# A change to a kernel

A Trainium2 kernel in raw Bass. Each change is traced through the code before it is run; then its result is given, and at the end why.

## The inputs

From the reference program:

~~~python
D_MODEL = 1024
BATCH = 1
SEQ = 512
DEPTH = 1
D_MIX = D_MODEL
D_A = D_MIX // 2
D_B = D_MIX - D_A
CHUNK = 128
H_A = 4
HD_A = D_A // H_A
H_B = 4
HD_B = D_B // H_B
CONV_W = 31
D_FF = 4 * D_MODEL
IN_COLS = 2 * D_A + 2 * D_B
EPS = 1e-6
HEAD_DIM = 64
DSA_HEADS = 8
DIFF_HEADS = 4
DIFF_DIM = 64
IDX_HEADS = 8
IDX_DIM = 64
TOPK_MAX = 256
D_FF_2 = 4 * D_MODEL
ROPE_THETA = 10000.0
Q_BLOCK = 128
NEG = -1e30
DSA_W = DSA_HEADS * HEAD_DIM
DIFF_W = DIFF_HEADS * 2 * DIFF_DIM
MIX_W = DSA_W + DIFF_W
IN_SIZES = (DSA_W, DSA_W, DSA_W,
            IDX_HEADS * IDX_DIM, IDX_DIM, IDX_HEADS,
            DIFF_W, DIFF_W, DIFF_W)
IN_COLS_2 = int(sum(IN_SIZES))
SPLIT_POINTS = tuple(int(v) for v in np.cumsum(IN_SIZES)[:-1])
f32 = jnp.float32
_drawn_inputs = setup_inputs
def setup_inputs(seed=0):
    out = dict(first_inputs(seed))
    for name, value in second_inputs(seed + 1).items():
        if name != "x":
            out[name + "_2"] = value
    return out
def setup_inputs(seed=0):
    import zlib
    import numpy as np
    out = dict(_drawn_inputs(seed))
    spreads = {}
    factors = {'sgu_ln_g': 9.54,
     'sgu_ln_b': 23.607,
     'conv_ln_b': 3.391,
     'g_post_mix_2': 3.989,
     'g_pre_mlp_2': 12.617,
     'g_post_mlp_2': 45.136,
     'g_diff_sub_2': 12.129,
     'lambda_q1_2': 43.528,
     'lambda_k1_2': 200.0,
     'lambda_q2_2': 2.781,
     'sgu_b': 3.059}
    for name, (base, spread) in spreads.items():
        noise = np.random.default_rng([zlib.crc32(name.encode()), seed]).standard_normal(out[name].shape)
        drawn = base * np.exp(spread * noise) if base else spread * noise
        out[name] = __import__('jax').numpy.asarray(drawn.astype(out[name].dtype))
    for name, factor in factors.items():
        out[name] = (out[name] * factor).astype(out[name].dtype)
    return out
~~~

## The kernel

This version passes the check below. Parts that the changes do not touch are left out, as marked.

~~~python
from contextlib import ExitStack
import math
import numpy as np
import concourse.bass as bass
from concourse import mybir
F32 = mybir.dt.float32
F32R = mybir.dt.float32r
ALU = mybir.AluOpType
ACT = mybir.ActivationFunctionType
P = 128
D = 1024
S = 512
KT = D // P
TB = S // P
FF = 4 * D
FT = FF // P
FH = FT // 2
TAPS = 31
PAD = TAPS - 1
HEADS = 8
HD = 64
TOPK = 128
DIFF_HEADS = 4
EPS = 1e-6
NEG = -1e30
TAKEN = -3e38
LAM_INIT = 0.8 - 0.6 * math.exp(0.0)
IDX_SCALE = (8 ** -0.5) * (64 ** -0.5)
ATT_SCALE = 64 ** -0.5
SLOTS = 4
POOL_TILES = 2
C_GLU = 0
C_V = C_GLU + 8
C_U = C_V + 4
C_OUT1 = C_U + 4
C_FF1 = C_OUT1 + 8
C_IDXK = C_FF1 + 4 * FH
C_QI = C_IDXK + 1
C_QD = C_QI + 4
C_KD = C_QD + 4
C_VD = C_KD + 4
C_VA = C_VD + 4
C_QA = C_VA + 4
C_KA = C_QA + 4
C_OUT2 = C_KA + 4
C_FF2 = C_OUT2 + 8
CHUNKS = C_FF2 + 4 * FH
E_V, E_U, E_OUT1 = 8, 12, 16
E_FF1 = E_OUT1 + 16
E_P2 = E_FF1 + 2 * FH
E_VD = E_P2 + 13
E_VA = E_VD + 4
E_QA = E_VA + 4
E_OUT2 = E_QA + 8
E_FF2 = E_OUT2 + 16
DIFF_TILES = DIFF_HEADS * TB
TILES = DIFF_TILES + HEADS * TB
FILL_FROM = 21
SPREAD_AT = {11: 0, 12: 1, 19: 2, 21: 3}
HIGH_AT = {18: 0, 19: 1, 20: 2, 22: 3}
OUT2_BANKS = (0, 6, 2, 3)
STEPS_AFTER = (2, 1, 1, 1, 1, 1, 1, 1)
def pieces_at(n):
    if n < FILL_FROM:
        return range(0)
    doubled = (24, 28, 32, 36)
    first = n - FILL_FROM + sum(d < n for d in doubled)
    return range(first, first + 1 + (n in doubled))
def tile_of(n):
    if n < DIFF_TILES:
        return True, n // TB, n % TB
    return False, (n - DIFF_TILES) // TB, n % TB
def score_tile(n):
    return 2 * n if n < DIFF_TILES else DIFF_TILES + n
COLS = {}
# ... lines 76 to 81 left out
NCOLS = _at
ROW_LNG, ROW_LNB, ROW_BS, ROW_LAM = 0, S, 2 * S, 3 * S
NROWS = 3 * S + 4 * HD
def build(nc, a):
    ctx = ExitStack()
    with ctx:
        place = [nc.sbuf_base + (-nc.sbuf_base) % 64]
        def size(shape):
            return 4 * int(np.prod(shape[1:]))
        def at(name, shape, dt, offset):
            return nc.alloc_sbuf_tensor_at(name, shape, dt, offset=offset)
        def sb(name, shape, dt=F32):
            offset = place[0]
            place[0] += size(shape) + (-size(shape)) % 32
            return at(name, shape, dt, offset)
        def sem(name):
            return ctx.enter_context(nc.semaphore(name))
# ... lines 99 to 109 left out
        ones = sb("ones", [P, P])
        center = sb("center", [P, P])
        mask = sb("mask", [P, S])
        inv = sb("inv", [P, 2])
# ... lines 114 to 116 left out
        ss = sb("ss", [P, S])
        sq = [sb(f"sq{i}", [P, S]) for i in range(2)]
        diag = sb("diag", [P, TB, P])
        sd = sb("sd", [P, 8])
        rn = sb("rn", [P, 8])
# ... lines 122 to 166 left out
        bank = [ctx.enter_context(nc.psum_tensor(f"bank{i}", [P, S], F32)) for i in range(8)]
        NB = bank[7]
# ... lines 169 to 176 left out
        sums_done, sd_ready, diag_ready, bc_done, bc_used = (
            sem("sums_done"), sem("sd_ready"), sem("diag_ready"), sem("bc_done"), sem("bc_used"))
        xh_ready, xl_ready, sq_ready, sq_added = sem("xh_ready"), sem("xl_ready"), sem("sq_ready"), sem("sq_added")
        evacuated, down_out = sem("evacuated"), sem("down_out")
# ... lines 181 to 206 left out
        def col(name, k, n=1):
            return cols[:, COLS[name] + k:COLS[name] + k + n]
        block = ctx.enter_context(nc.Block())
        @block.sync
        def _(sp):
            stream = a["wstream"]
            for k in range(KT):
                for c in {0: (0,), 2: (1,), 7: (2,)}.get(k, ()):
                    sp.dma_start(raw[c][:], stream[c]).then_inc(raw_loaded[c], 16)
                sp.dma_start(x[:, k], a["xT"][k]).then_inc(x_loaded[k], 16)
            sp.dma_start(raw[3][:], stream[3]).then_inc(raw_loaded[3], 16)
            with sp.Fori(1, CHUNKS // SLOTS) as i:
                for c in range(SLOTS):
                    sp.wait_ge(split_ready, i * SLOTS + (c - SLOTS + 1))
                    sp.dma_start(raw[c][:], stream[bass.ds(i * SLOTS + c, 1), :, :].rearrange("a p n -> (a p) n")
                                 ).then_inc(raw_loaded[c], 16)
            for n in range(CHUNKS // SLOTS * SLOTS, CHUNKS):
                sp.wait_ge(split_ready, n - SLOTS + 1)
                sp.dma_start(raw[n % SLOTS][:], stream[n]).then_inc(raw_loaded[n % SLOTS], 16)
            vector_tiles = KT - POOL_TILES
            for k in range(vector_tiles):
                sp.wait_ge(result_step, 2 * (k - k % 2) + 3 + k % 2)
                sp.dma_start(a["out"][k], x[:, k]).then_inc(stored, 16)
                if k % 3 == 2:
                    j = k // 3
                    sp.wait_ge(pool_result, 2 * j + 2)
                    sp.dma_start(a["out"][vector_tiles + j], x[:, vector_tiles + j]).then_inc(stored, 16)
            sp.wait_ge(stored, 16 * KT)
        @block.gpsimd
        def _(pool):
            nc.gpsimd.memset(ident[:], 0.0).then_inc(consts_ready, 1)
            nc.gpsimd.memset(mask[:], 0.0).then_inc(consts_ready, 1)
            nc.gpsimd.memset(center[:], -1.0 / P).then_inc(consts_ready, 1)
            pool.wait_ge(consts_ready, 3)
# ... lines 241 to 244 left out
            nc.gpsimd.affine_select(out=mask[:, S - P:], in_=mask[:, S - P:], compare_op=ALU.is_ge, fill=NEG,
                                    base=0, pattern=[[-1, P]], channel_multiplier=1).then_inc(consts_ready, 1)
            nc.gpsimd.memset(ones[:], 1.0).then_inc(consts_ready, 1)
            nc.gpsimd.memset(inv[:, 0:1], 1.0 / D).then_inc(consts_ready, 1)
            nc.gpsimd.memset(inv[:, 1:2], 1.0 / P).then_inc(consts_ready, 1)
            nc.gpsimd.memset(eps[:], EPS).then_inc(consts_ready, 1)
            nc.gpsimd.memset(gpad[:, :, 0:PAD], 0.0).then_inc(consts_ready, 1)
            def high(c):
                nc.gpsimd.tensor_scalar(wh[c][:], raw[c][:], 1.0, 1.0, ALU.mult, ALU.mult).then_inc(high_ready, 1)
            def low(c):
                nc.gpsimd.tensor_tensor(wl[c][:], raw[c][:], wh[c][:].bitcast(F32), ALU.subtract
                                        ).then_inc(split_ready, 1)
# ... lines 257 to 273 left out
            nc.gpsimd.affine_select(out=sguw[:], in_=sguw[:], compare_op=ALU.is_ge, fill=0.0, base=0,
                                    pattern=[[0, 4], [1, P]], channel_multiplier=-1).then_inc(sguw_masked, 1)
            def split_rounds(first, last):
                with pool.Fori(first, last) as i:
                    for c in range(SLOTS):
                        pool.wait_ge(raw_loaded[c], i * 16 + 16)
                        pool.wait_ge(chunk_done, i * SLOTS + (c - SLOTS + 1))
                        pool.sem_inc(slot_open, 1)
                        high(c)
                        pool.wait_ge(high_ready, i * SLOTS + (c + 1))
                        low(c)
            def split_chunk(n):
                pool.wait_ge(raw_loaded[n % SLOTS], 16 * (n // SLOTS + 1))
                pool.wait_ge(chunk_done, n - SLOTS + 1)
                high(n % SLOTS)
                pool.wait_ge(high_ready, n + 1)
                low(n % SLOTS)
            def glu(j):
                pool.wait_ge(sig_ready, j + 1)
                pool.wait_ge(glu_ready, j)
                nc.gpsimd.tensor_tensor(gpad[:, j, PAD:], gpad[:, j, PAD:], tmb[j][:], ALU.mult).then_inc(glu_ready, 1)
            def head_low(h):
                pool.wait_ge(mixb_high, h + 1)
                nc.gpsimd.tensor_tensor(ul[:, 4 + h], tmb[2 + h % 2][:], uh[:, 4 + h].bitcast(F32), ALU.subtract
                                        ).then_inc(mixb_low, 1)
            def v_shift():
                for t in range(TB):
                    pool.wait_ge(v_gained, t + 1)
                    nc.gpsimd.tensor_tensor(vg[:, t], vg[:, t], rows[:, ROW_LNB:ROW_LNB + S], ALU.add
                                            ).then_inc(v_done, 1)
# ... lines 304 to 319 left out
            split_rounds(last_round + 1, C_FF2 // SLOTS + 1)
            pool.wait_ge(bc_used, 13)
            pool.wait_ge(ym_gained, KT)
            pool.wait_ge(y_scaled, 1)
# ... lines 324 to 326 left out
            for n in range(CHUNKS // SLOTS * SLOTS, CHUNKS):
                split_chunk(n)
            pool.wait_ge(bc_used, 15)
            for j in range(POOL_TILES):
                k = KT - POOL_TILES + j
# ... lines 332 to 335 left out
        def _(pe):
            mm = nc.tensor.matmul
            def three(out, wh_, wl_, mh, ml, start, stop):
                mm(out, wh_, mh, start=start, stop=False)
                mm(out, wh_, ml, start=False, stop=False)
                return mm(out, wl_, mh, start=False, stop=stop)
            def chunk_transposed(s, out, mh, ml, operand=None, tiles0=0, start=True, stop=True, halfway=None):
                for k in range(8):
                    if operand is not None:
                        pe.wait_ge(operand[0], operand[1] + k + 1)
                    ks = slice(k * P, k * P + P)
                    last = three(out, wh[s][:, ks], wl[s][:, ks], mh[:, tiles0 + k], ml[:, tiles0 + k],
                                 start and k == 0, stop and k == 7)
                    if k == 3 and halfway is not None:
                        halfway()
                last.then_inc(chunk_done, 1)
            def group_natural(n0, b0, before, between=()):
                for j in range(4):
                    s = (n0 + j) % SLOTS
                    pe.wait_ge(split_ready, n0 + j + 1)
                    for t in range(TB):
# ... lines 357 to 366 left out
                        if j == 3 and t < 3:
                            last.then_inc(natural_done, 1)
                    last.then_inc(chunk_done, 1)
                    for stage in between[j:j + 1]:
                        stage()
            def several(n0, banks, operand, norm_at, norm, evacuated_before=None, lag=0):
                for turn in range(8 + lag * (len(banks) - 1)):
                    if turn == norm_at:
                        norm()
                    for c, b in enumerate(banks):
                        k = turn - lag * c
                        if not 0 <= k < 8:
                            continue
                        s = (n0 + c) % SLOTS
                        ks = slice(k * P, k * P + P)
                        pe.wait_ge(operand[0], operand[1] + k + 1)
                        if n0 + c == 0 and k == 0:
                            pe.wait_ge(half_split, 1)
                        if k == (4 if n0 + c == 0 else 0):
                            pe.wait_ge(split_ready, n0 + c + 1)
                        if k == 0 and evacuated_before is not None:
                            pe.wait_ge(evacuated, evacuated_before + c + 1)
                        last = three(bank[b][:], wh[s][:, ks], wl[s][:, ks], xh[:, k], xl[:, k], k == 0, k == 7)
                        if k == 7:
                            last.then_inc(chunk_done, 1)
            def norm_sums(i, src, which, ready, count, src2=None, at=0):
                if i >= 1 and at == 0:
                    pe.wait_ge(bc_used, i)
                pe.wait_ge(ready, count)
                for t in range(TB):
                    last = mm(NB[:, at + t:at + t + 1], src[:, t * P:t * P + P], inv[:, which:which + 1], start=True, stop=True)
                if src2 is not None:
                    for t in range(TB):
                        last = mm(NB[:, 4 + t:5 + t], src2[:, t * P:t * P + P], inv[:, which:which + 1],
                                  start=True, stop=True)
                last.then_inc(sums_done, 1)
            def norm_spread(i):
                pe.wait_ge(diag_ready, i + 1)
                mm(NB[:], ones[:], diag[:].rearrange("p a b -> p (a b)"), start=True, stop=True).then_inc(bc_done, 1)
            def conv_center(h):
                if h:
                    pe.wait_ge(cm_ready, h)
                pe.wait_ge(conv_step, (h + 1) * TAPS)
                mm(bank[4][:], center[:], conv_a[:, h % 2], start=True, stop=False)
                mm(bank[4][:], center[:], conv_o[:, h % 2], start=False, stop=True).then_inc(centered, 1)
            def mix_tokens(h):
                if h == 0:
                    pe.wait_ge(sguw_masked, 1)
                    pe.wait_ge(v_done, TB)
                if h >= 2:
                    pe.wait_ge(mix_used, h - 1)
                out = bank[5 + h % 2]
                for c in range(TB):
                    mm(out[:, c * P:c * P + P], vg[:, c, h * P:h * P + P], sguw[:, h], start=True, stop=False)
                    last = mm(out[:, c * P:c * P + P], ones[0:1, :], rows[0:1, ROW_BS + h * P:ROW_BS + h * P + P],
                              start=False, stop=True)
                last.then_inc(mixed, 1)
            pe.wait_ge(consts_ready, 11)
            several(C_GLU, (0, 1), (xl_ready, 0), 8, lambda: norm_sums(0, ss, 0, sq_added, KT), lag=2)
            norm_spread(0)
            for n in range(C_GLU + 2, C_V):
                pe.wait_ge(split_ready, n + 1)
                if n >= 4:
                    pe.wait_ge(evacuated, n - 3)
                chunk_transposed(n % SLOTS, bank[n % 4][:], xh, xl)
                if n == C_GLU + 7:
                    conv_center(0)
            group_natural(C_V, 0, E_V - 4, between=(lambda: norm_sums(1, sq[0], 1, head_sq, 1), lambda: norm_spread(1),
                                                    lambda: None, lambda: conv_center(1)))
            for m in range(4):
                n = C_U + m
                pe.wait_ge(split_ready, n + 1)
                pe.wait_ge(evacuated, n - 3)
                chunk_transposed(n % SLOTS, bank[m][:], xh, xl)
                if m == 0:
                    norm_sums(2, sq[1], 1, head_sq, 2)
                if m == 1:
                    norm_spread(2)
            pe.wait_ge(rows_loaded, 16)
            for h in range(4):
                mix_tokens(h)
            def out1(side, m, ks):
                n = C_OUT1 + 4 * side + m
                pe.wait_ge(split_ready, n + 1)
                for o in range(2):
# ... lines 452 to 457 left out
                    for k in ks:
                        pe.wait_ge((mixa_low, mixb_low)[side], k + 1)
                        ws = slice(k * 256 + o * P, k * 256 + o * P + P)
                        last = three(bank[b][:], wh[n % SLOTS][:, ws], wl[n % SLOTS][:, ws],
                                     uh[:, 4 * side + k], ul[:, 4 * side + k], k == 0, k == 3)
                if ks[-1] == 3:
                    last.then_inc(chunk_done, 1)
            for m in range(4):
                out1(0, m, range(4))
# ... lines 467 to 480 left out
            out1(1, 3, range(4))
            def feed_forward(c0, e0, down0, xl0, ul0, i, squares, together):
                for h in range(2):
                    up0 = c0 + 2 * FH * h
                    first = 0
                    if h == 0:
                        first = 1
                        several(up0, range(together), (xl_ready, xl0), 7, lambda: norm_sums(i, ss, 0, sq_added, squares),
                                evacuated_before=e0 - 4)
                        for c in range(together, 4):
                            pe.wait_ge(split_ready, up0 + c + 1)
                            pe.wait_ge(evacuated, e0 + c - 3)
                            chunk_transposed((up0 + c) % SLOTS, bank[c][:], xh, xl,
                                             halfway=(lambda: norm_spread(i)) if c == together else None)
                    with pe.Fori(first, FH // 4) as r:
                        for c in range(4):
                            pe.wait_ge(split_ready, r * 4 + (up0 + c + 1))
                            pe.wait_ge(evacuated, r * 4 + (e0 + h * FH + c - 3))
                            chunk_transposed((up0 + c) % SLOTS, bank[c][:], xh, xl)
                    dn0 = up0 + FH
                    for c in range(4):
                        o, kk = divmod(c, 2)
                        pe.wait_ge(split_ready, dn0 + c + 1)
                        if kk == 0 and down0 + 8 * h:
                            pe.wait_ge(down_out, down0 + 8 * h + o - 1)
                        chunk_transposed((dn0 + c) % SLOTS, bank[4 + o][:], uh, ul, tiles0=8 * kk,
                                         operand=(ul_ready, ul0 + h * FH + 8 * kk) if o == 0 else None,
                                         start=kk == 0, stop=kk == 1)
                    with pe.Fori(1, 4) as r:
                        for c in range(4):
                            o, kk = divmod(c, 2)
                            pe.wait_ge(split_ready, r * 4 + (dn0 + c + 1))
                            if kk == 0:
                                pe.wait_ge(down_out, r * 2 + (down0 + 8 * h + o - 1))
                            chunk_transposed((dn0 + c) % SLOTS, bank[4 + o][:], uh, ul, tiles0=8 * kk,
                                             start=kk == 0, stop=kk == 1)
            feed_forward(C_FF1, E_FF1, 0, KT, 0, 5, 2 * KT, 2)
            def project(n, u, operand=None):
                pe.wait_ge(split_ready, n + 1)
                pe.wait_ge(evacuated, E_P2 + u - 3)
                chunk_transposed(n % SLOTS, bank[u % 4][:], xh, xl, operand=operand)
            def logits(i0):
                for i in range(i0, i0 + 4):
                    tb, h = 1 + i // HEADS, i % HEADS
                    N = (tb + 1) * P
                    if i == 0:
# ... lines 527 to 530 left out
                        pe.wait_ge(wnat_ready, 1)
                        pe.wait_ge(bc_used, 8)
                    if i >= 4:
                        pe.wait_ge(relu_out, i - 3)
                    r = slice(64 * (h % 2), 64 * (h % 2) + 64)
                    mm(bank[4 + i % 4][:, 0:N], qi[r, h // 2, tb * P:tb * P + P], ki[r, 0:N],
                       start=True, stop=True).then_inc(logit_done, 1)
            project(C_IDXK, 0, operand=(xl_ready, 2 * KT))
            norm_sums(6, ss, 0, sq_added, 4 * KT, src2=ss2)
            project(C_QI, 1)
            norm_spread(6)
            project(C_QI + 1, 2)
            pe.wait_ge(bc_used, 7)
            norm_spread(7)
            project(C_QI + 2, 3)
            pe.wait_ge(evacuated, E_P2 + 1)
            for t in range(TB):
                last = nc.tensor.transpose(bank[6][:, t * 32:t * 32 + 32], tmp[3][64:96, t * P:t * P + P],
                                           ident[64:96, 64:96])
            last.then_inc(wi_transposed, 1)
            project(C_QI + 3, 4)
            project(C_QD, 5)
# ... lines 553 to 558 left out
            def scores(n):
                diff, h, tb = tile_of(n)
                N = (tb + 1) * P
# ... lines 562 to 569 left out
                for g in ((2 * h, 2 * h + 1) if diff else (h,)):
# ... lines 571 to 574 left out
                    mm(bank[4 + i % 2][:, 0:N], q[r, g // 2, tb * P:tb * P + P], k[r, g // 2, 0:N],
                       start=True, stop=True).then_inc(scores_done, 1)
            def turn(n):
                diff, h, tb = tile_of(n)
                pe.wait_ge(probs_ready, n + 1)
                if n == DIFF_TILES:
                    pe.wait_ge(evacuated, E_OUT2)
                elif n:
                    pe.wait_ge(pT_ready, n if diff else n - 1)
                out = bank[3 if diff or n % 2 else 0]
                for j in range(tb + 1):
                    last = nc.tensor.transpose(out[:, j * P:j * P + P], probs[2 * (n % 3)][:, j * P:j * P + P], ident[:])
                last.then_inc(turned, 1)
            def values(n):
                diff, h, tb = tile_of(n)
# ... lines 590 to 604 left out
                for j in range(tb + 1):
                    last = mm(out[:, tb * P:tb * P + P], v[:, j, cs], pT[n % 2][:, j * P:j * P + P],
                              start=j == 0, stop=j == tb)
                last.then_inc(pv_done, 1)
            def out2_part(o, k, slot, out):
                pe.wait_ge(xl_ready, 3 * KT + (k + 4) % 8 + 1)
                ws = slice(k % 4 * 256 + o % 2 * P, k % 4 * 256 + o % 2 * P + P)
                return three(out[:], wh[slot][:, ws], wl[slot][:, ws], xh[:, k], xl[:, k], k % 4 == 0, k % 4 == 3)
            def out2_piece(piece):
                o, k = divmod(piece, 4)
                n = C_OUT2 + o // 2
                if k == 0:
                    if o % 2 == 0:
                        pe.wait_ge(split_ready, n + 1)
                    if o == 1:
                        pe.wait_ge(bc_used, 12)
                    if o >= 2:
                        pe.wait_ge(evacuated, E_OUT2 + o - 1)
                last = out2_part(o, 4 + k, n % SLOTS, bank[(2, 7)[o % 2]])
                if k == 3:
                    last.then_inc(chunk_done if o % 2 else even_out_done, 1)
            def step(n):
                if n + 2 <= DIFF_TILES:
# ... lines 628 to 639 left out
                if n in SPREAD_AT:
                    h = SPREAD_AT[n]
                    pe.wait_ge(bc_used, 8 + h)
                    norm_spread(8 + h)
            step(-2)
# ... lines 645 to 651 left out
                    step(n)
                    n += 1
            for m in range(n, TILES + 1):
                step(m)
            def out2(m, ks):
                n = C_OUT2 + 4 + m
                pe.wait_ge(split_ready, n + 1)
                if m == 0 and ks[0] == 0:
                    pe.wait_ge(xl_ready, 3 * KT + 4 + 3)
                if m == 1 and ks[0] == 0:
                    pe.wait_ge(evacuated, E_OUT2 + 8)
                for o in (2 * m, 2 * m + 1):
                    if m >= 2:
                        pe.wait_ge(evacuated, E_OUT2 + 8 + o - 3)
                    for k in ks:
                        last = out2_part(o, k, n % SLOTS, bank[OUT2_BANKS[o % 4]])
                    if ks[-1] == 3:
                        last.then_inc(chunk_done if o % 2 else even_out_done, 1)
            out2(0, range(3))
            out2(1, range(3))
            out2(0, range(3, 4))
            out2(1, range(3, 4))
            out2(2, range(4))
            out2(3, range(4))
            norm_sums(12, ss, 0, sq_added, 5 * KT)
            norm_spread(12)
            feed_forward(C_FF2, E_FF2, 16, 4 * KT, 2 * FH, 13, 6 * KT, 3)
            pe.wait_ge(bc_used, 14)
            pe.wait_ge(sq_added, 7 * KT - 1)
            pe.wait_ge(sq_ready, 7 * KT)
            for t in range(TB):
                ts = slice(t * P, t * P + P)
                mm(NB[:, t:t + 1], ss[:, ts], inv[:, 0:1], start=True, stop=False)
                last = mm(NB[:, t:t + 1], sq[1][:, ts], inv[:, 0:1], start=False, stop=True)
            last.then_inc(sums_done, 1)
            norm_spread(14)
        @block.scalar
        def _(act):
            A = nc.scalar.activation
            act.dma_start(cols[:], a["cols"]).then_inc(cols_loaded, 16)
            act.wait_ge(consts_ready, 11)
            A(soft[:, 0:1], eps[:], ACT.Copy).then_inc(table_loaded, 1)
            def norm_sd(i):
                act.wait_ge(sums_done, i + 1 if i < 7 else i)
                A(sd[:, 0:TB], NB[:, 0:TB], ACT.Sqrt, bias=eps[:]).then_inc(sd_ready, 1)
            def norm_rb(i, out, first=None):
                act.wait_ge(bc_done, i + 1)
                if first is not None:
                    act.wait_ge(*first)
                A(out[:], NB[:], ACT.Copy).then_inc(bc_used, 1)
            squares = [0]
            def square(src, scale=1.0):
                i = squares[0]
                if i >= 2:
                    act.wait_ge(sq_added, i - 1)
                A(sq[i % 2][:], src, ACT.Square, scale=scale).then_inc(sq_ready, 1)
                squares[0] += 1
            act.wait_ge(cols_loaded, 16)
            act.wait_ge(consts_ready, 11)
# ... lines 711 to 718 left out
            def sigmoid(j):
                act.wait_ge(evacuated, 2 * j + 2)
                A(tmb[j][:], tmp[j][:], ACT.Sigmoid).then_inc(sig_ready, 1)
            def head_in(h):
                act.wait_ge(centered, h + 1)
                if h >= 2:
                    act.wait_ge(bc_used, h)
                    act.wait_ge(sums_done, h)
                A(cm[:, h % 2], bank[4][:], ACT.Copy).then_inc(cm_ready, 1)
                act.wait_ge(cm_ready, h + 1)
                if h < 2:
                    act.wait_ge(sq_added, KT)
                A(sq[h % 2][:], cm[:, h % 2], ACT.Square).then_inc(head_sq, 1)
            def head_out(h):
                act.wait_ge(bc_used, h + 2)
                if h >= 2:
                    act.wait_ge(mixb_low, h - 1)
                else:
                    act.wait_ge(glu_ready, h + 3)
                A(tmb[2 + h % 2][:], tmp[2 + h % 2][:], ACT.Silu, scale=col("conv_g", h), bias=col("conv_lb", h)
                  ).then_inc(silu_ready, 1)
                act.wait_ge(silu_ready, h + 1)
                A(uh[:, 4 + h], tmb[2 + h % 2][:], ACT.Copy).then_inc(mixb_high, 1)
            def u_gelu(j):
                act.wait_ge(evacuated, E_U + j + 1)
                A(ug[:, j], tmp[j % 2][:], ACT.Gelu).then_inc(u_ready, 1)
            def v_gelu(t):
                if t < 3:
                    act.wait_ge(natural_done, t + 1)
                else:
                    act.wait_ge(chunk_done, C_V + 4)
                A(vg[:, t], bank[t][:], ACT.Gelu, scale=rn1[:, t:t + 1]).then_inc(evacuated, 1)
            def a_high(h):
                act.wait_ge(mix_used, h + 1)
                A(uh[:, h], tmb[h % 2][:], ACT.Copy).then_inc(mixa_high, 1)
# ... lines 754 to 782 left out
            for k in range(KT):
                act.wait_ge(evacuated, E_OUT1 + 8 + k + 1)
                A(xh[:, k], x[:, k], ACT.Copy, scale=col("norm2", k)).then_inc(xh_ready, 1)
                if k == 0:
                    act.wait_ge(sums_done, 5)
                square(x[:, k])
            norm_sd(5)
# ... lines 790 to 792 left out
            def hidden(e0, u0):
                for h in range(2):
                    with act.Fori(0, FH // 4) as r:
                        for c in range(4):
                            act.wait_ge(evacuated, r * 4 + (e0 + h * FH + c + 1))
                            if u0 or h:
                                act.wait_ge(ul_ready, r * 4 + (u0 + h * FH + c - 3))
                            A(tmb[c][:], tmp[c][:], ACT.Square).then_inc(square_ready, 1)
                            A(uh[:, bass.ds(r * 4 + c, 1), :].rearrange("p a n -> p (a n)"), tmp[c][:], ACT.Square
                              ).then_inc(uh_ready, 1)
# ... lines 803 to 810 left out
            act.wait_ge(second_mean, 1)
            A(sd[:, 4:8], rn[:, 4:8], ACT.Sqrt, bias=eps[:]).then_inc(sd_ready, 1)
            act.wait_ge(lam_dots, 2)
            A(nlam[:, 2:4], nlam[:, 0:2], ACT.Exp).then_inc(lam_exp, 1)
            norm_rb(6, rb)
            norm_rb(7, rb2)
            def move_rope(g, dst, m):
                act.wait_ge(rope_ready, g + 1)
                for hh in range(4):
                    for part in range(2):
                        p0 = 64 * (hh % 2) + 32 * part
                        act.dma_start(dst[p0:p0 + 32, 2 * m + hh // 2], ropey[32 * hh:32 * hh + 32, g % 2, part]
                                      ).then_inc(rope_moved[g % 2], 16)
# ... lines 824 to 831 left out
            def relu(i0):
                for i in range(i0, i0 + 4):
                    N = (2 + i // HEADS) * P
                    act.wait_ge(logit_done, i + 1)
                    if i >= 4:
                        act.wait_ge(score_step, i - 3)
                    else:
                        act.wait_ge(sq_added, 4 * KT)
                    A(relus[i % 4][:, 0:N], bank[4 + i % 4][:, 0:N], ACT.Relu).then_inc(relu_out, 1)
            def natural(dst, n0, before):
                for t in range(TB):
                    if t < 3:
                        act.wait_ge(natural_done, before + t + 1)
                    else:
                        act.wait_ge(chunk_done, n0 + 4)
                    A(dst[:, t], bank[(1 + t) % 4][:], ACT.Copy, scale=rn1[:, t:t + 1]).then_inc(evacuated, 1)
# ... lines 848 to 859 left out
            def exp(n):
                diff, h, tb = tile_of(n)
                N = (tb + 1) * P
                for e in range(2 if diff else 1):
                    slot = 2 * (n % 3) + e
                    act.wait_ge(shifted, score_tile(n) + e + 1)
                    A(probs[slot][:, 0:N], probs[slot][:, 0:N], ACT.Exp, scale=-1.0, bias=soft[:, slot:slot + 1],
                      accum_out=soft[:, 8 + slot:9 + slot]).then_inc(exp_done, 1)
            def keep_turned(n):
                diff, h, tb = tile_of(n)
                N = (tb + 1) * P
                act.wait_ge(turned, n + 1)
                if n >= 2:
                    act.wait_ge(pv_done, n - 1)
                else:
                    act.wait_ge(score_step, 24)
                A(pT[n % 2][:, 0:N], bank[3 if diff or n % 2 else 0][:, 0:N], ACT.Copy).then_inc(pT_ready, 1)
            def keep_output(h):
                act.wait_ge(pv_done, 4 * (h + 1))
                if h == 0:
                    act.wait_ge(ki_moved, 64)
                    act.wait_ge(rope_ready, 6)
                if h >= 2:
                    act.wait_ge(sums_done, 6 + h)
                A(kept[h][:], bank[1 if h == 3 else 6][:], ACT.Copy).then_inc(o_kept, 1)
                act.wait_ge(o_kept, h + 1)
                A(sq[h % 2][:], kept[h][:], ACT.Square).then_inc(head_sq, 1)
            def step(n):
                if 0 <= n < TILES:
# ... lines 889 to 901 left out
                if n in (9, 17):
                    act.wait_ge(sums_done, n // 8 * 2 + 7)
                    A(sd[:, 0:8], NB[:, 0:8], ACT.Sqrt, bias=eps[:]).then_inc(sd_ready, 1)
                if n in HIGH_AT:
                    h = HIGH_AT[n]
                    act.wait_ge(chunk_done, C_OUT2)
                    act.wait_ge(bc_used, 9 + h)
                    A(xh[:, 4 + h], kept[h][:], ACT.Copy).then_inc(xh_ready, 1)
                if n > DIFF_TILES and n % 8 == 0:
# ... lines 911 to 929 left out
            for k in range(KT):
                act.wait_ge(evacuated, E_OUT2 + 8 + k + 1)
                if k == 0:
                    act.wait_ge(sums_done, 11)
                square(ym[:, k])
                if k == KT - 1:
# ... lines 936 to 954 left out
        def _(dve):
            V = nc.vector
            chain = [0]
            def link(ins):
                chain[0] += 1
                ins.then_inc(dve_chain, 1)
                dve.wait_ge(dve_chain, chain[0])
            def mul(out, p, q):
                return V.tensor_tensor(out, p, q, ALU.mult)
            squares = [0]
            lows = [0]
            def add_square(acc, first):
                i = squares[0]
                dve.wait_ge(sq_ready, i + 1)
                if first:
                    V.tensor_copy(acc[:], sq[i % 2][:]).then_inc(sq_added, 1)
                else:
                    dve.wait_ge(sq_added, i)
                    V.tensor_tensor(acc[:], acc[:], sq[i % 2][:], ALU.add).then_inc(sq_added, 1)
                squares[0] += 1
            def low_part(k, src, gain):
                dve.wait_ge(xh_ready, lows[0] + 1)
                V.scalar_tensor_tensor(out=xl[:, k], in0=src, scalar=gain, in1=xh[:, k].bitcast(F32),
                                       op0=ALU.mult, op1=ALU.subtract).then_inc(xl_ready, 1)
                lows[0] += 1
            def low_of(k, src):
                dve.wait_ge(xh_ready, lows[0] + 1)
                V.tensor_tensor(xl[:, k], src, xh[:, k].bitcast(F32), ALU.subtract).then_inc(xl_ready, 1)
                lows[0] += 1
            def spread(i, r):
                if i:
                    dve.wait_ge(bc_done, i)
                V.tensor_tensor(diag[:], ident[:].unsqueeze(1).to_broadcast([P, TB, P]),
                                r.unsqueeze(2).to_broadcast([P, TB, P]), ALU.mult).then_inc(diag_ready, 1)
            def norm_diag(i, keep=None):
                dve.wait_ge(sd_ready, i + 1 if i < 8 else i - 1)
                if i:
                    dve.wait_ge(diag_ready, i)
                link(V.reciprocal(rn[:, 0:TB], sd[:, 0:TB]))
                if keep is not None:
                    link(V.tensor_copy(keep[:], rn[:, 0:TB]))
                spread(i, rn[:, 0:TB])
            dve.wait_ge(cols_loaded, 16)
            dve.wait_ge(consts_ready, 11)
            for k in range(KT):
                low_part(k, x[:, k], col("norm1", k))
                add_square(ss, k == 0)
            norm_diag(0, keep=rn1)
            dve.wait_ge(bc_used, 1)
            def value(j):
                dve.wait_ge(chunk_done, C_GLU + 2 * j + 1)
                mul(gpad[:, j, PAD:], bank[(2 * j) % 4][:], rb[:]).then_inc(evacuated, 1)
            def gate(j):
                dve.wait_ge(chunk_done, C_GLU + 2 * j + 2)
                mul(tmp[j][:], bank[(2 * j + 1) % 4][:], rb[:]).then_inc(evacuated, 1)
            def glu(j):
                dve.wait_ge(sig_ready, j + 1)
                mul(gpad[:, j, PAD:], gpad[:, j, PAD:], tmb[j][:]).then_inc(glu_ready, 1)
            steps = [0]
            def conv(taps):
                for i in range(steps[0], steps[0] + taps):
                    j, t = divmod(i, TAPS)
                    if t == 0:
# ... lines 1018 to 1025 left out
                    elif t == 1:
                        ins = V.tensor_scalar(acc, src, w, None, ALU.mult)
                    else:
                        dve.wait_ge(conv_step, i - 1)
# ... lines 1030 to 1032 left out
            def u_scale(j):
                dve.wait_ge(chunk_done, C_U + j + 1)
                dve.wait_ge(evacuated, E_U)
                if j >= 2:
                    dve.wait_ge(u_ready, j - 1)
                else:
                    dve.wait_ge(sig_ready, 4)
                mul(tmp[j % 2][:], bank[j % 4][:], rb[:]).then_inc(evacuated, 1)
            def head_scale(h):
                dve.wait_ge(bc_done, h + 2)
                if h >= 2:
                    dve.wait_ge(silu_ready, h - 1)
                mul(tmp[2 + h % 2][:], cm[:, h % 2], NB[:]).then_inc(bc_used, 1)
            def head_low(h):
                dve.wait_ge(mixb_high, h + 1)
                dve.wait_ge(mixb_low, h)
                V.tensor_tensor(ul[:, 4 + h], tmb[2 + h % 2][:], uh[:, 4 + h].bitcast(F32), ALU.subtract
                                ).then_inc(mixb_low, 1)
            def v_moments(t):
                dve.wait_ge(evacuated, E_V + t + 1)
                link(V.bn_stats(stats[:, t, 0:6], vg[:, t]))
                V.bn_aggr(mvs[:, t, 0:2], stats[:, t, 0:6]).then_inc(v_stats, 1)
            def v_factors():
                dve.wait_ge(v_std, 1)
                link(V.reciprocal(mvs[:, :, 3:4], mvs[:, :, 2:3]))
                link(mul(mvs[:, :, 5:6], mvs[:, :, 0:1], mvs[:, :, 3:4]))
                V.tensor_scalar(mvs[:, :, 4:5], mvs[:, :, 5:6], -1.0, None, ALU.mult).then_inc(v_factor, 1)
            def v_gain(t):
                dve.wait_ge(v_normed, t + 1)
                mul(vg[:, t], vg[:, t], rows[:, ROW_LNG:ROW_LNG + S]).then_inc(v_gained, 1)
            def gated(h):
                dve.wait_ge(mixed, h + 1)
                dve.wait_ge(u_ready, h + 1)
                if h >= 2:
                    dve.wait_ge(mixa_low, h - 1)
                mul(tmb[h % 2][:], bank[5 + h % 2][:], ug[:, h]).then_inc(mix_used, 1)
            def gated_low(h):
                dve.wait_ge(mixa_high, h + 1)
                V.tensor_tensor(ul[:, h], tmb[h % 2][:], uh[:, h].bitcast(F32), ALU.subtract).then_inc(mixa_low, 1)
            def out1(k, side):
                dve.wait_ge(chunk_done, C_OUT1 + 4 * side + k // 2 + 1)
                if side:
                    dve.wait_ge(evacuated, E_OUT1 + KT)
                b = (0, 1, 2, 3, 5, 6, 2, 3)[k] if side else k % 4
                V.tensor_tensor(x[:, k], bank[b][:], x[:, k], ALU.add).then_inc(evacuated, 1)
# ... lines 1078 to 1147 left out
            def x1_low(k):
                low_part(k, x[:, k], col("norm2", k))
# ... lines 1150 to 1165 left out
            norm_diag(5)
            dve.wait_ge(bc_used, 6)
            def hidden(h, e0, u0, up0):
                with dve.Fori(0, FH // 4) as r:
                    for c in range(4):
                        dve.wait_ge(chunk_done, r * 4 + (up0 + c + 1))
                        if u0 or h:
                            dve.wait_ge(uh_ready, r * 4 + (u0 + h * FH + c - 3))
                        V.scalar_tensor_tensor(out=tmp[c][:], in0=bank[c][:], scalar=0.0, in1=rb[:], op0=ALU.max,
                                               op1=ALU.mult).then_inc(evacuated, 1)
                        dve.wait_ge(uh_ready, r * 4 + (u0 + h * FH + c + 1))
                        V.tensor_tensor(ul[:, bass.ds(r * 4 + c, 1), :].rearrange("p a n -> p (a n)"), tmb[c][:],
                                        uh[:, bass.ds(r * 4 + c, 1), :].rearrange("p a n -> p (a n)").bitcast(F32),
                                        ALU.subtract).then_inc(ul_ready, 1)
            def down_loop(dn0, acc, add, done0):
                with dve.Fori(0, 4) as r:
                    for o in range(2):
                        dve.wait_ge(chunk_done, r * 4 + (dn0 + 2 * o + 2))
                        dst = acc[:, bass.ds(r * 2 + o, 1), :].rearrange("p a n -> p (a n)")
                        if add:
                            V.tensor_tensor(dst, bank[4 + o][:], dst, ALU.add).then_inc(down_out, 1)
                        else:
                            V.tensor_copy(dst, bank[4 + o][:]).then_inc(down_out, 1)
            def down_tile(k, dn0, acc, done0):
                dve.wait_ge(chunk_done, dn0 + 2 * k + 2)
                dve.wait_ge(down_out, done0)
                V.tensor_tensor(acc[:, k], bank[4 + k % 2][:], acc[:, k], ALU.add).then_inc(down_out, 1)
# ... lines 1193 to 1215 left out
            link(mul(stats[:, 0, 0:4], rn[:, 0:4], NB[:, 4:8]))
            mul(rn[:, 4:8], stats[:, 0, 0:4], rn[:, 0:4]).then_inc(second_mean, 1)
            dve.wait_ge(sd_ready, 8)
            link(V.reciprocal(stats[:, 1, 0:4], sd[:, 4:8]))
            link(mul(rn1[:], stats[:, 1, 0:4], rn[:, 0:4]))
            spread(6, rn1[:])
            spread(7, rn[:, 0:4])
            dve.wait_ge(bc_used, 7)
            dve.wait_ge(tables_loaded, 32)
            mul(cosr[:], cosr[:], rb[:]).then_inc(tables_scaled, 1)
# ... lines 1226 to 1238 left out
            def rope_first(g, n, first):
                dve.wait_ge(chunk_done, n + 1)
                if g:
                    dve.wait_ge(rope_ready, g)
                else:
                    dve.wait_ge(ki_ready, 1)
                mul(tmp[0][:], first[:], cosr[:]).then_inc(rope_step, 1)
                mul(tmb[3][:], first[:], sinr[:]).then_inc(evacuated, 1)
            def rope_second(g, n, second):
                dve.wait_ge(chunk_done, n + 2)
                mul(tmp[1][:], second[:], sinr[:]).then_inc(rope_step, 1)
                mul(tmp[2][:], second[:], cosr[:]).then_inc(evacuated, 1)
            def rope_join(g, out0):
                if g >= 2:
                    dve.wait_ge(rope_moved[g % 2], 128 * (g // 2))
                dve.wait_ge(rope_step, 3 * g + 2)
                V.tensor_tensor(ropey[:, g % 2, 0], tmp[0][:], tmp[1][:], ALU.subtract).then_inc(rope_step, 1)
                dve.wait_ge(evacuated, out0 + 2)
                dve.wait_ge(rope_step, 3 * g + 3)
                V.tensor_tensor(ropey[:, g % 2, 1], tmp[2][:], tmb[3][:], ALU.add).then_inc(rope_ready, 1)
            def early_rope(g):
                rope_first(g, C_QI + 2 * g, bank[(2 * g + 1) % 4])
                rope_second(g, C_QI + 2 * g, bank[(2 * g + 2) % 4])
                rope_join(g, E_P2 + 1 + 2 * g)
            def index_scores(i0):
                for i in range(i0, i0 + 4):
                    tb, h = 1 + i // HEADS, i % HEADS
                    N = (tb + 1) * P
# ... lines 1267 to 1280 left out
            def top(rounds):
                for _ in range(rounds):
                    for q in range(3):
                        N = (q + 2) * P
# ... lines 1285 to 1287 left out
                    for q in range(3):
                        N = (q + 2) * P
# ... lines 1290 to 1293 left out
            early_rope(0)
            dve.wait_ge(bc_used, 8)
            for k in range(KT):
                V.scalar_tensor_tensor(out=x[:, k], in0=x[:, k], scalar=col("final", k), in1=rb2[:], op0=ALU.mult,
# ... lines 1298 to 1315 left out
            def shift(n):
                diff, h, tb = tile_of(n)
                N = (tb + 1) * P
# ... lines 1319 to 1328 left out
            def normalise(n):
                diff, h, tb = tile_of(n)
                N = (tb + 1) * P
# ... lines 1332 to 1344 left out
                else:
                    dve.wait_ge(exp_done, score_tile(n) + 1)
                    link(V.reciprocal(soft[:, f:f + 1], soft[:, 8 + slot:9 + slot]))
                    V.tensor_scalar(p, p, soft[:, f:f + 1], None, ALU.mult).then_inc(probs_ready, 1)
            def step(n):
                if 0 <= n < TILES:
# ... lines 1351 to 1358 left out
                if n in SPREAD_AT:
                    h = SPREAD_AT[n]
                    dve.wait_ge(bc_done, 9 + h)
                    V.scalar_tensor_tensor(out=kept[h][:], in0=kept[h][:], scalar=diff_gain[:], in1=NB[:],
                                           op0=ALU.mult, op1=ALU.mult).then_inc(bc_used, 1)
                    if h % 2 == 0:
                        spread(9 + h, rn[:, 4:8])
# ... lines 1366 to 1374 left out
            for c, steps in enumerate(STEPS_AFTER):
# ... lines 1376 to 1383 left out
                        n += 1
                    rope_join(g, E_QA + c - 1)
                else:
                    rope_first(g, C_QA + c, bank[c % 3])
                    top(1)
                if c == 6:
                    dve.wait_ge(top_step, marks[0])
                    for tb in range(1, TB):
                        N = (tb + 1) * P
                        V.tensor_scalar(work[:, tb, 0:N], work[:, tb, 0:N], TAKEN / 2, NEG, ALU.is_gt, ALU.mult
                                        ).then_inc(top_step, 1)
                    dve.wait_ge(top_step, marks[0] + 3)
            for m in range(n, TILES + 1):
                step(m)
            low_of(3, bank[1][:])
            dve.wait_ge(evacuated, E_OUT2 + 8)
            for k in range(KT):
                if k % 2:
                    dve.wait_ge(chunk_done, C_OUT2 + 4 + k // 2 + 1)
                else:
                    dve.wait_ge(even_out_done, 4 + k // 2 + 1)
                V.tensor_tensor(ym[:, k], bank[OUT2_BANKS[k % 4]][:], ym[:, k], ALU.add).then_inc(evacuated, 1)
                if k:
                    add_square(ss, k == 1)
            add_square(ss, False)
            norm_diag(12)
            dve.wait_ge(bc_done, 13)
            dve.wait_ge(ym_gained, 1)
            mul(ym[:, 0], ym[:, 0], NB[:]).then_inc(y_scaled, 1)
            for k in range(KT):
                dve.wait_ge(y_scaled, k + 1)
                V.tensor_tensor(x[:, k], x[:, k], ym[:, k], ALU.add).then_inc(x4_step, 1)
                if k:
                    low_part(k - 1, x[:, k - 1], col("pre_mlp", k - 1))
                    add_square(ss, k == 1)
            dve.wait_ge(x4_step, KT)
            low_part(KT - 1, x[:, KT - 1], col("pre_mlp", KT - 1))
            add_square(ss, False)
            norm_diag(13)
            dve.wait_ge(bc_used, 14)
            hidden(0, E_FF2, 2 * FH, C_FF2)
            down_loop(C_FF2 + FH, y, False, 16)
            hidden(1, E_FF2, 2 * FH, C_FF2 + 2 * FH)
            for k in range(KT):
                down_tile(k, C_FF2 + 3 * FH, y, 24)
                if k:
                    add_square(ss, k == 1)
            norm_diag(14)
            dve.wait_ge(bc_done, 15)
            dve.wait_ge(y_gained, KT)
            for k in range(0, KT - POOL_TILES, 2):
                if k == 2:
                    dve.wait_ge(bc_used, 15)
                for j in (k, k + 1):
                    mul(y[:, j], y[:, j], rb[:] if k else NB[:]).then_inc(result_step, 1)
                for j in (k, k + 1):
                    dve.wait_ge(result_step, k + j + 1)
                    V.tensor_tensor(x[:, j], x[:, j], y[:, j], ALU.add).then_inc(result_step, 1)
def kernel(**inputs):
# ... lines 1443 to 1445 left out
    f32 = np.float32
    def columns(v):
        return np.reshape(v, (-1, P)).T
    def tiles(w, n):
        k, m = w.shape
        return w.reshape(k // P, P, m // n, n).transpose(2, 1, 0, 3).reshape(m // n, P, -1)
    def natural(w):
        return w.reshape(4, 2, P, 512).transpose(0, 2, 1, 3).reshape(4, P, 1024)
    def halves(w):
        return w.reshape(D, 2, 4, 2, 32).transpose(0, 1, 3, 2, 4).reshape(D, 512)
    def down(w):
        return w.reshape(2, 2, 8, P, 8, P).transpose(0, 4, 1, 3, 2, 5).reshape(2, 16, P, 1024)
    def feed_forward(w_up, w_down):
        up, dn = tiles(w_up, P).reshape(2, FH, P, 1024), down(w_down)
        return [up[0], dn[0], up[1], dn[1]]
# ... lines 1461 to 1480 left out
    arrays = {
# ... lines 1482 to 1486 left out
        "cos": np.tile(np.cos(angle), (4, 1)),
        "sin": np.tile(np.sin(angle), (4, 1)),
# ... lines 1489 to 1492 left out
    a = {n: nc.dram_tensor(n, v.shape, mybir.dt.from_np(v.dtype), kind="ExternalInput").ap()
         for n, v in arrays.items()}
    a["out"] = nc.dram_tensor("out", (KT, P, S), F32, kind="ExternalOutput").ap()
# ... lines 1496 to 1499 left out
~~~

## The check

Each version is built for the chip and then run in the instruction-level simulator with its race detector on. The run must end, and the outputs must be finite and agree with the reference within bounds. A version can fail by a data race, a semaphore race, a deadlock, NaN or inf, wrong values, a read of memory that it has not written, or a refusal by the build. The simulator fills memory that was never written with NaN and refuses most reads of bytes that still belong to an earlier tile.

## Change 1, to the kernel above

~~~diff
--- before.py
+++ after.py
@@ -28,6 +28,7 @@
 IDX_SCALE = (8 ** -0.5) * (64 ** -0.5)
 ATT_SCALE = 64 ** -0.5
 SLOTS = 4
+WARM_START, WARM_MIDDLE, WARM_END = 9, 4, 1
 POOL_TILES = 2
 C_GLU = 0
 C_V = C_GLU + 8
@@ -400,6 +401,14 @@
                         last = mm(NB[:, 4 + t:5 + t], src2[:, t * P:t * P + P], inv[:, which:which + 1],
                                   start=True, stop=True)
                 last.then_inc(sums_done, 1)
+            def norm_sums_last(i, count):
+                pe.wait_ge(bc_used, i)
+                pe.wait_ge(sq_added, count - 1)
+                pe.wait_ge(sq_ready, count)
+                for t in range(TB):
+                    mm(NB[:, t:t + 1], ss[:, t * P:t * P + P], inv[:, 0:1], start=True, stop=False)
+                    last = mm(NB[:, t:t + 1], sq[1][:, t * P:t * P + P], inv[:, 0:1], start=False, stop=True)
+                last.then_inc(sums_done, 1)
             def norm_spread(i):
                 pe.wait_ge(diag_ready, i + 1)
                 mm(NB[:], ones[:], diag[:].rearrange("p a b -> p (a b)"), start=True, stop=True).then_inc(bc_done, 1)
@@ -421,7 +430,11 @@
                     last = mm(out[:, c * P:c * P + P], ones[0:1, :], rows[0:1, ROW_BS + h * P:ROW_BS + h * P + P],
                               start=False, stop=True)
                 last.then_inc(mixed, 1)
+            def keep_warm(turns, columns):
+                for _ in range(turns):
+                    mm(bank[0][:, 0:columns], ones[:], mask[:, 0:columns], start=True, stop=True)
             pe.wait_ge(consts_ready, 11)
+            keep_warm(WARM_START, P)
             several(C_GLU, (0, 1), (xl_ready, 0), 8, lambda: norm_sums(0, ss, 0, sq_added, KT), lag=2)
             norm_spread(0)
             for n in range(C_GLU + 2, C_V):
@@ -673,17 +686,13 @@
             out2(1, range(3, 4))
             out2(2, range(4))
             out2(3, range(4))
-            norm_sums(12, ss, 0, sq_added, 5 * KT)
+            norm_sums_last(12, 5 * KT)
             norm_spread(12)
+            keep_warm(WARM_MIDDLE, S)
             feed_forward(C_FF2, E_FF2, 16, 4 * KT, 2 * FH, 13, 6 * KT, 3)
-            pe.wait_ge(bc_used, 14)
-            pe.wait_ge(sq_added, 7 * KT - 1)
-            pe.wait_ge(sq_ready, 7 * KT)
-            for t in range(TB):
-                ts = slice(t * P, t * P + P)
-                mm(NB[:, t:t + 1], ss[:, ts], inv[:, 0:1], start=True, stop=False)
-                last = mm(NB[:, t:t + 1], sq[1][:, ts], inv[:, 0:1], start=False, stop=True)
-            last.then_inc(sums_done, 1)
+            keep_warm(WARM_END, S)
+            norm_sums_last(14, 7 * KT)
+            keep_warm(WARM_END, S)
             norm_spread(14)
         @block.scalar
         def _(act):
@@ -986,11 +995,16 @@
                     dve.wait_ge(bc_done, i)
                 V.tensor_tensor(diag[:], ident[:].unsqueeze(1).to_broadcast([P, TB, P]),
                                 r.unsqueeze(2).to_broadcast([P, TB, P]), ALU.mult).then_inc(diag_ready, 1)
-            def norm_diag(i, keep=None):
+            def norm_diag(i, keep=None, last_squares=False):
                 dve.wait_ge(sd_ready, i + 1 if i < 8 else i - 1)
                 if i:
                     dve.wait_ge(diag_ready, i)
-                link(V.reciprocal(rn[:, 0:TB], sd[:, 0:TB]))
+                if last_squares:
+                    squares[0] += 1
+                    V.reciprocal(rn[:, 0:TB], sd[:, 0:TB]).then_inc(sq_added, 1)
+                    dve.wait_ge(sq_added, squares[0])
+                else:
+                    link(V.reciprocal(rn[:, 0:TB], sd[:, 0:TB]))
                 if keep is not None:
                     link(V.tensor_copy(keep[:], rn[:, 0:TB]))
                 spread(i, rn[:, 0:TB])
@@ -1405,8 +1419,7 @@
                 V.tensor_tensor(ym[:, k], bank[OUT2_BANKS[k % 4]][:], ym[:, k], ALU.add).then_inc(evacuated, 1)
                 if k:
                     add_square(ss, k == 1)
-            add_square(ss, False)
-            norm_diag(12)
+            norm_diag(12, last_squares=True)
             dve.wait_ge(bc_done, 13)
             dve.wait_ge(ym_gained, 1)
             mul(ym[:, 0], ym[:, 0], NB[:]).then_inc(y_scaled, 1)
~~~

### Trace

1. The diff in order.
 - Constants `WARM_START, WARM_MIDDLE, WARM_END = 9, 4, 1`.
 - New `norm_sums_last(i, count)` on PE: waits on `bc_used`, `sq_added`, `sq_ready`; reads `ss`, `sq[1]`, `inv`; writes NB (bank 7); increments `sums_done`.
 - New `keep_warm`: matmuls of `ones` by `mask` into `bank[0]`, with no semaphore.
 - `keep_warm(9, 128)` after `consts_ready` 11.
 - Norm 12 uses `norm_sums_last(12, 40)`, then `keep_warm(4, 512)` follows its spread.
 - The inline norm 14 becomes a call, with `keep_warm(1, 512)` before and after.
 - DVE `norm_diag` gains `last_squares`: the reciprocal increments `sq_added` instead of `dve_chain`.
 - DVE drops the eighth `add_square` of the ym group and calls `norm_diag(12, last_squares=True)`.

2. `keep_warm` operands. `ones` and `mask` are F32 in SBUF, each on 128 partitions. The output is `bank[0][:, 0:columns]`, at most 512 fp32, which is one 2 KiB bank. Matmul into PSUM is legal, and every call has `start=True, stop=True`, so nothing stale is accumulated.

3. Start call. Are `ones` and `mask` written before the first read? Pool increments `consts_ready` after each memset and select: three memsets, the printed mask select, ones, two of inv, eps and gpad make nine, and left-out lines 241 to 244 supply the rest. The passing code already gates `ones`, `inv` and `ident` on 11. The mask memset and its select are among the counted increments, so at 11 both are complete. Columns 0:128 are zeros from the memset, unless an unseen line changes them. No other engine has touched `bank[0]` yet; the next writer is `several(C_GLU, (0, 1), ...)` on PE with `k == 0` as start. The Trainium skill's TensorE page says matmuls start and complete in program order, so that overwrite lands last.

4. Values with S columns. The mask's last 128 columns hold NEG = -1e30 on one triangle. A column sum is at most 127 entries, about -1.27e32, far inside the fp32 range. The result stays in `bank[0]` until a `start=True` matmul overwrites it. No infinity arises.

5. Middle call: can DVE still be reading `bank[0]`? `OUT2_BANKS` puts o = 0 and o = 4 there, and DVE reads it in `V.tensor_tensor(ym[:, k], bank[OUT2_BANKS[k % 4]][:], ...)`. For k = 4 that increments `evacuated` to E_OUT2+13. ACT runs `act.wait_ge(evacuated, E_OUT2 + 8 + k + 1)` before `square(ym[:, k])`; for k = 7 that is E_OUT2+16. PE waits for `sq_ready` 40, which comes from that last square. So all eight DVE reads precede PE's norm 12, and the warm matmuls come after it. Afterwards `several` on bank 0 waits `evacuated` E_FF2-4+1 = E_OUT2+13, already met, and starts with start=True. Ordered.

6. End calls: the last DVE read of `bank[0]` is in `hidden(1, ...)`, r = 3, c = 0. In PE's down phase of h = 1, operand `(ul_ready, 2*FH + FH + 8*kk)` with k = 7, kk = 1 demands `ul_ready` 2FH+2FH = 64. DVE's 64th `ul_ready` follows `uh_ready`, which follows ACT's wait on `evacuated` for every tile. Down tiles use banks 4 and 5, NB is bank 7, and DVE's final loop reads rb or NB. Nobody reads bank 0 during either end call.

7. Norm 12 count. ACT's `square` uses a running index; 4·KT = 32 squares precede the ym group, as `norm_sums(6, ..., 4 * KT)` shows. The ym squares have indices 32 to 39, and index 39 is odd, so it lies in `sq[1]`. DVE's loop adds for k = 1..7, seven additions, indices 32 to 38, the first a copy into `ss`; `sq_added` reaches 39. PE waits `sq_added` ≥ 39 and `sq_ready` ≥ 40, then computes mean(ss) + mean(sq[1]) per token. That equals the former eight-term sum. Each t has start then stop before the next t begins; a later start clears the bits but not the data of the finished column, as the Trainium skill's PSUM page states.

8. Does NB remain protected? `bc_used` ≥ 12 is what `norm_sums` with i = 12 and at = 0 waited for, so that wait is kept. Out2 pieces also used bank 7, but their evacuation precedes E_OUT2+16, already implied in step 5.

9. DVE reciprocal. `squares[0]` was 39 after the loop; `+= 1` makes 40. `norm_diag` first waits `sd_ready` 11 (i-1 for i ≥ 8), which ACT raises after `sums_done` of norm 12. PE's sums need `sq_added` 39, so the increment to 40 cannot overtake the 39th. `dve.wait_ge(sq_added, 40)` then orders the write of `rn` before `spread` reads it. Skipping `link` leaves `chain[0]` and `dve_chain` both unadvanced, so later links agree.

10. Removed `add_square(ss, False)`: its `sq_ready` 40 wait now reaches DVE through PE and `sd_ready`. Its read of `sq[1]` moved to PE. Can ACT overwrite `sq[1]` too early? Square index 40 writes `sq[0]` and waits `sq_added` 39, after index 38 was added. Index 41 writes `sq[1]` and waits `sq_added` 40, the reciprocal's increment, which follows PE's completed sums. Closed precisely by the new increment.

11. Can DVE overwrite `ss` while PE reads? The next `tensor_copy` into `ss` comes after DVE passed `sd_ready`, hence after `sums_done`. It waits `sq_ready` 41 and raises `sq_added` to 41; the following add waits 41. Eight additions bring 48 = 6·KT, which `norm_sums(13, ...)` in feed_forward requires.

12. Could another wait need 40 earlier? PE asked for 5·KT only in the replaced call. ACT lines 936 to 954 are left out; an ACT wait for 40 ahead of norm 12's square root would stall, but no printed line has one.

13. Norm 14: `norm_sums_last(14, 56)` waits `bc_used` 14, `sq_added` 55, `sq_ready` 56, matching the removed lines. `norm_diag(14)` keeps `link`. The warm matmul between sums and spread touches bank 0 only, so ACT's NB read cannot collide.

14. `mask` late in the kernel: lines 122 to 166 are left out, so an overlay on its bytes cannot be ruled out there; `mask` takes its own slot through `sb`, and no printed line writes it after Pool's setup.

15. Weighing: no fault follows from printed lines. The riskiest new access is PE's read of `sq[1]` for norm 12 against ACT's square 41, closed by `V.reciprocal(...).then_inc(sq_added, 1)` after `sd_ready`. The warm writes to `bank[0]` are closed by the `sq_ready` and `ul_ready` chains. The forecast is a pass, with residual doubt over the left-out ACT lines and SBUF overlays.

Verdict before the run: it passes the check (chance of passing: 91 in 100).

### Result

The version passed the check.

## Why change 1 passed

A near version failed with a data race:

~~~text
PsumBankConflict: PSUM bank conflict (core 0): DVE READ(bank5) and the earlier PE WRITE(bank5) both use PSUM bank 5, partitions 0-31, and nothing orders them: the earlier instruction is PE instruction #4996 and engine DVE is only synchronized with PE instructions through #4995.
Prior Instruction I-4795 :  PE Matmult out=[dt.float32@bank5_set:[[512, 128], [1, 512]]] in=[dt.float32@mask_69_set:[[512, 128], [1, 512]], dt.float32@ones_67_set:[[128, 128], [1, 128]]] start_tensor_calc=True stop_tensor_calc=True tile_size=(128, 128) tile_position=(0, 0) 
[cut]
~~~

From that version to this one:

~~~diff
--- before.py
+++ after.py
@@ -433,5 +433,5 @@
             def keep_warm(turns, columns):
                 for _ in range(turns):
-                    mm(bank[5][:, 0:columns], ones[:], mask[:, 0:columns], start=True, stop=True)
+                    mm(bank[0][:, 0:columns], ones[:], mask[:, 0:columns], start=True, stop=True)
             pe.wait_ge(consts_ready, 11)
             keep_warm(WARM_START, P)
~~~

The easiest place to break is the first `keep_warm(WARM_END, S)`. It follows the last down matmuls with no wait before it, while DVE may still run `down_tile`, which reads `bank[4 + k % 2]`, so banks 4 and 5.

The line that keeps it right is `mm(bank[0][:, 0:columns], ...)`. The last DVE read of bank 0 is in `hidden(1, ...)`. PE's wait for `ul_ready` 64 in the second half's down phase already orders that read before the warm matmul.

The near version wrote `bank[5]`. Its message shows a 512-column matmul of `mask` and `ones`, so not a start call. DVE is ordered only through #4995, and the write is #4996. Likely #4995 is the last down matmul, which carries `chunk_done`, and the read is `down_tile(7)`. The middle call does not fit, because later bank 5 reads wait for later `chunk_done` counts.

The deciding rule is in the message and the PSUM page: two engines on one bank and quadrant need an order. Start=True would also overwrite the unread sum; the near version was not run on a chip.

The moved square is safe too: PE waits `sq_added` 39 and `sq_ready` 40, and the reciprocal's increment to 40 holds back square 41, which reuses `sq[1]`.

The trace in hindsight. Step 6 decided it: it traced the last bank 0 read to `ul_ready` 64 and noted that down tiles use banks 4 and 5, which is where the near version failed. Steps 7, 9 and 10 closed the moved square, and their counts 39, 40 and 41 recount correctly. Step 3 leaned on left-out lines for two of the 11 `consts_ready` increments, step 12 on left-out ACT lines, and step 14 on a possible overlay of `mask`. Within the simulator's check, the pass settles those three doubts.

To carry over. When filler matmuls without semaphores are put into a PE stream, check for their target PSUM bank that each other engine's last read is already ordered before them by a wait PE has made, especially just after the last accumulation that another engine has yet to read.
